# A change to a kernel

A Trainium2 kernel in raw Bass. Each change is traced through the code before it is run; then its result is given, and at the end why.

## The inputs

From the reference program:

~~~python
D_MODEL = 1024
BATCH = 1
SEQ = 128
DEPTH = 2
DEC_BATCH = 1
DEC_SEQ = 512
PAST_LEN = 128
GRID_W = 64
N_HEADS = 8
HEAD_DIM = 64
W_ATT = N_HEADS * HEAD_DIM
NA_ROWS = 8
NA_COLS = 16
NA_SPAN = 2 * NA_COLS
ROPE_BASE = 10000.0
Q_BLOCK = 128
W_CONV = 512
CONV_K = 31
W_POOL = 512
POOL_WINDOWS = (2, 4, 8, 16)
POOL_GROUP = W_POOL // len(POOL_WINDOWS)
W_SGU = 512
SGU_GROUPS = 4
SGU_GROUP_W = W_SGU // SGU_GROUPS
SGU_CHUNK = 128
N_BRANCH = 4
BRANCH_W = 512
N_EXPERTS = 16
EC_CAPACITY = 2
D_EXPERT = 1024
EPS = 1e-6
NEG_INF = -1e30
IN_SIZES = (W_ATT, W_ATT, W_ATT, 2 * W_CONV, W_POOL, W_SGU, W_SGU, N_BRANCH * D_MODEL)
D_IN = sum(IN_SIZES)
IN_SPLITS = tuple(int(s) for s in np.cumsum(IN_SIZES)[:-1])
kernel_name = "hybrid_diffusion_parallel_mixer_step"
_drawn_inputs = setup_inputs
def setup_inputs(seed: int = 0) -> dict:
    key = jax.random.key(seed)
    ks = iter(jax.random.split(key, 40))
    nrm = lambda shape, s: jax.random.normal(next(ks), shape, jnp.float32) * s
    D = D_MODEL
    return {
        'x_prompt': nrm((BATCH, SEQ, D), 1.0),
        'x_sample': nrm((DEC_BATCH, DEC_SEQ, D), 1.0),
        'cache_k': nrm((DEC_BATCH, DEPTH, N_HEADS, PAST_LEN, HEAD_DIM), 1.0),
        'cache_v': nrm((DEC_BATCH, DEPTH, N_HEADS, PAST_LEN, HEAD_DIM), 1.0),
        'c': nrm((DEC_BATCH, D), 1.0),
        'c_ctx': nrm((D,), 1.0),
        'w_ada': nrm((DEPTH, D, 6 * D), 0.5 * D ** -0.5),
        'b_ada': nrm((DEPTH, 6 * D), 0.02),
        'norm1_g': 1.0 + nrm((DEPTH, D), 0.02),
        'w_in': nrm((DEPTH, D, D_IN), D ** -0.5),
        'rpb': nrm((DEPTH, N_HEADS, 2 * NA_ROWS - 1, 2 * NA_COLS - 1), 0.1),
        'conv_w': nrm((DEPTH, CONV_K, W_CONV), CONV_K ** -0.5),
        'conv_b': nrm((DEPTH, W_CONV), 0.02),
        'conv_ln_g': 1.0 + nrm((DEPTH, W_CONV), 0.02),
        'conv_ln_b': nrm((DEPTH, W_CONV), 0.02),
        'pool_w': nrm((DEPTH, len(POOL_WINDOWS), POOL_GROUP, POOL_GROUP), POOL_GROUP ** -0.5),
        'pool_scale': 1.0 + nrm((DEPTH, W_POOL), 0.02),
        'sgu_ln_g': 1.0 + nrm((DEPTH, W_SGU), 0.02),
        'sgu_ln_b': nrm((DEPTH, W_SGU), 0.02),
        'sgu_w': nrm((DEPTH, SGU_GROUPS, SGU_CHUNK, SGU_CHUNK), SGU_CHUNK ** -0.5),
        'sgu_b': 1.0 + nrm((DEPTH, SGU_GROUPS, SGU_CHUNK), 0.02),
        'w_branch': nrm((DEPTH, N_BRANCH, BRANCH_W, D), BRANCH_W ** -0.5),
        'w_out': nrm((DEPTH, D, D), D ** -0.5),
        'norm2_g': 1.0 + nrm((DEPTH, D), 0.02),
        'w_router': nrm((DEPTH, D, N_EXPERTS), D ** -0.5),
        'w1': nrm((DEPTH, N_EXPERTS, D, D_EXPERT), D ** -0.5),
        'w3': nrm((DEPTH, N_EXPERTS, D, D_EXPERT), D ** -0.5),
        'w2': nrm((DEPTH, N_EXPERTS, D_EXPERT, D), D_EXPERT ** -0.5),
        'final_g': 1.0 + nrm((D,), 0.02),
    }
def setup_inputs(seed=0):
    import zlib
    import numpy as np
    out = dict(_drawn_inputs(seed))
    spreads = {}
    factors = {'cache_k': 3.915,
     'cache_v': 3.288,
     'norm1_g': 2.902,
     'rpb': 8.0,
     'conv_b': 7.116,
     'conv_ln_g': 8.0,
     'conv_ln_b': 21.395,
     'pool_scale': 8.0,
     'sgu_ln_g': 8.0,
     'sgu_ln_b': 8.0,
     'sgu_b': 8.0,
     'norm2_g': 6.863,
     'final_g': 7.448}
    for name, (base, spread) in spreads.items():
        noise = np.random.default_rng([zlib.crc32(name.encode()), seed]).standard_normal(out[name].shape)
        drawn = base * np.exp(spread * noise) if base else spread * noise
        out[name] = __import__('jax').numpy.asarray(drawn.astype(out[name].dtype))
    for name, factor in factors.items():
        out[name] = (out[name] * factor).astype(out[name].dtype)
    return out
~~~

## The kernel

This version passes the check below. Parts that the changes do not touch are left out, as marked.

~~~python
from contextlib import ExitStack
import numpy as np
import concourse.bass as bass
# ... lines 4 to 9 stand in the diff
P = 128
LAYERS = 2
D = 1024
KC = D // P
LAT, CTX = 512, 128
TOK = LAT + CTX
HALF = TOK // 2
TT = TOK // P
HEADS, HD = 8, 64
# ... lines 19 to 21 left out
BC = BW // P
# ... lines 23 to 27 left out
PLEN = PPAD + LAT + PPAD + CTX + PPAD
PCTX = PPAD + LAT + PPAD
NE = 16
CAPL, CAPC = 2 * LAT // NE, 2 * CTX // NE
CAP = CAPL + CAPC
HALVES = 2 * NE
# ... lines 34 to 44 left out
ADA_BLOCKS = 12
ADA_EARLY = (4, 4)
# ... lines 47 to 57 left out
HK = KC // 2
# ... lines 59 to 68 left out
EXP_BLOCKS = 6
FIRST_BLOCKS, LOOP_BLOCKS, LAST_BLOCKS = 4, 3 * (HALVES - 2), 2
STAGES = 4
SLOT_OF, FILL_OF, MIX_AT, EXP_AT, BLOCK_AT = [], [], [], [], [{}, {}]
# ... lines 73 to 103 left out
def staged_before(l, n):
# ... lines 105 to 111 stand in the diff
SQ_AT, ADD_AT, NORM_AT = {}, {}, {}
# ... lines 113 to 125 stand in the diff
    v_turned=5, v_tok=5, prob_pad=1, bias_built=24,
    s_done=20, s_ready=40, p_exp=40, p_norm=40, p_turned=40, pt_ready=40, o_done=20, o_ready=8,
    h_sum=4, h_third=1, sum_ready=104, gate_step=182, gate_copy=104, gate_sum=104, gate_sig=32, br_done=8, br_terms=12, br_sums=48, br_step=84, br_copy=48, br_sum=48, br_read=32, br_used=24, out_done=8, ctx_out_done=2, x_mixed=8, xc_mixed=2, ctx_squared=2, ctx_norm_sum=1, ctx_var=1, ctx_root=1, xc_norm=1, hc_act=4, hc_pool=4,
# ... lines 129 to 135 stand in the diff
        out[name] = at
        at += n
    return out, at
PAR, NPAR = _layout([("b_ada", 48), ("g1", KC), ("g2", KC), ("conv_b", BC), ("conv_g", BC),
# ... lines 140 to 148 left out
def step_kernel(nc, a):
    with ExitStack() as ctx:
        def sb(name, n):
            return ctx.enter_context(nc.sbuf_tensor(name, [P, n], F32))
        def sem(name):
            return ctx.enter_context(nc.semaphore(name))
        ring = sb("ring", SLOTS * 4096)
        region_x = sb("region_x", KC * TOK)
        hT = sb("hT", KC * TOK)
        region_m = sb("region_m", KC * TOK)
        region_b = sb("region_b", 3 * BC * TOK + BC * 656)
        region_r = sb("region_r", 7168)
# ... lines 161 to 163 left out
        sig = sb("sig", 2 * TOK)
        rstd = sb("rstd", 656)
# ... lines 166 to 169 left out
        PS = [ctx.enter_context(nc.psum_tensor(f"ps{i}", [P, 2, 512], F32)) for i in range(4)]
# ... lines 171 to 176 left out
        ones, ident, perm = con("ones", P), con("ident", P), con("perm", P)
        cosT, sinT = con("cos", LAT), con("sin", LAT)
        mod3 = mod[:, :].rearrange("p (c g) -> p c g", g=2)
        msc = mscale[:, :].rearrange("p (n k g) -> p n k g", n=2, g=2)
        sq2 = sq[:, :].rearrange("p (b t) -> p b t", b=2)
# ... lines 182 to 192 left out
        mod_next = sig[:, 0:96].rearrange("p (c g) -> p c g", g=2)
        ada_part = small[:, 80:112].rearrange("p (m g c) -> p m g c", m=4, g=4)
        zp = region_r[:, 0:4 * PLEN].rearrange("p (c t) -> p c t", c=BC)
        zp_flat = region_r[:, 0:4 * PLEN]
# ... lines 197 to 213 left out
        BK = BC // 2
# ... lines 215 to 244 left out
        ctx_sq = sig[:, 128:128 + KC * CTX].rearrange("p (k t) -> p k t", k=KC)
        nmax, rsum, rinv = small[:, 0:2], small[:, 2:4], small[:, 4:6]
        stats6 = small[:, 8:38].rearrange("p (t s) -> p t s", t=TT)
        stats2 = small[:, 38:48].rearrange("p (t s) -> p t s", t=TT)
# ... lines 249 to 258 stand in the diff
        HC = 4 * CAP
# ... lines 260 to 266 stand in the diff
        best_at = region_r[0:NE, 1408:1408 + CAP]
# ... lines 268 to 278 stand in the diff
        stage_in = [sem(f"stage_in{i}") for i in range(STAGES)]
        x_in = [sem("x_in0"), sem("x_in1")]
# ... lines 281 to 290 stand in the diff
            pool_d poolw_done pool_ready sgu_norm sgu_mixed sgu_ready turned roped
            v_turned v_tok prob_pad bias_built
            s_done s_ready p_exp p_norm p_turned pt_ready o_done o_ready
            h_sum h_third sum_ready gate_step gate_copy gate_sum gate_sig br_done br_terms br_sums br_step br_copy br_sum br_read br_used out_done ctx_out_done x_mixed xc_mixed ctx_squared ctx_norm_sum ctx_var ctx_root xc_norm hc_act hc_pool
# ... lines 295 to 301 stand in the diff
            n = {}
            def inc(ins, name=own, by=1):
                n[name] = n.get(name, 0) + by
                ins.then_inc(S[name], by)
                return n[name]
            def link(ins, name=own):
                eng.wait_ge(S[name], inc(ins, name))
            return link, inc
        def needs(eng, l):
            def need(name, n):
                eng.wait_ge(S[name], l * PER_LAYER[name] + n)
            return need
        @block.sync
        def _(sp):
# ... lines 316 to 324 left out
            for l in range(LAYERS):
# ... lines 326 to 338 left out
                for n, (name, p) in enumerate(MIX_ORDER[l]):
# ... lines 340 to 346 left out
                    if (l, n) == (0, 0):
                        sp.dma_start(first_block, a["w_conv0"]).then_inc(first_in, 16)
# ... lines 349 to 353 left out
                for n in range(SLOTS):
                    load(EXP_AT[l] + n, expert_block(n))
                need("h2_turned", TT)
                load_stage(SLOTS + 2)
# ... lines 358 to 369 stand in the diff
            sp.wait_ge(stored, 16 * KC)
            sp.wait_ge(kv_stored, 2 * 16 * LAYERS)
        @block.tensor
        def _(pe):
            pending = []
            def mm(*args, **kw):
                ins = pe.matmul(*args, **kw)
                if pending:
                    ins.then_inc(slot_used[pending.pop(0)], 1)
# ... lines 379 to 385 left out
            def columns(split):
                return ((0, 0, HALF), (1, HALF, TOK)) if split == "half" else ((0, 0, LAT), (1, LAT, TOK))
# ... lines 388 to 391 left out
            def norm_sum(key):
                if key[0] == "mix":
                    pe.wait_ge(S["square_used"], ADD_AT[key] + KC - 1)
                    mm(PS[2][:, 0, :], ones, rstd[:, 0:LAT], start=True, stop=True).then_inc(S["norm_sum"], 1)
                    return
                if key[1] == 0:
# ... lines 398 to 412 stand in the diff
                if k >= ACT_CHUNKS and where == "in":
                    pe.wait_ge(S["hc_ready"], (KC - ACT_CHUNKS) * l + k - ACT_CHUNKS + 1)
            def layer(l):
                need = needs(pe, l)
# ... lines 417 to 922 left out
                next_ada(("turn", 1), ("rows", 2), ("turn", 2), ("rows", 3), ("turn", 3))
# ... lines 924 to 931 stand in the diff
                        ins.then_inc(slot_used[pending.pop(0)], 1)
                    return ins
                def turn_rows(g, b=0):
                    if type(g) is int and g < 2:
                        pe.wait_ge(rows_in[0], l * (8 * NE) + 16)
                    else:
                        need("rows_split", g - 1)
                    for k in range(4):
# ... lines 940 to 952 stand in the diff
                        for k in range(KC):
                            for at in range(0, P, WCOLS):
                                z = (m, k, at) == (3, KC - 1, P - WCOLS)
                                ins = (pe.matmul if z else mm)(
# ... lines 957 to 959 left out
                    ins.then_inc(S[done], 1)
                    read(EXP_AT[l] + n)
                def expert_half(i, n, turns, second):
# ... lines 963 to 966 left out
                    if type(i) is not int or i:
                        need("xs_parked", i)
                    turn_rows(i + 2)
                    if type(i) is not int or i:
# ... lines 971 to 977 stand in the diff
                turn_rows(1, 1)
                expert_half(0, 0, 0, False)
# ... lines 980 to 1017 stand in the diff
        @block.scalar
        def _(sc):
# ... lines 1020 to 1022 left out
# ... lines 1023 to 1034 stand in the diff
                sc.activation(ap, ap, ACT.Sqrt).then_inc(S["root_ready"], 1)
            def modulate(l, norm, chunks=range(KC)):
                at = KC * NORM_AT["mix" if norm else "in", l]
                for k in chunks:
# ... lines 1039 to 1043 left out
                    sc.activation(h[:, k, 0:LAT], h[:, k, 0:LAT], ACT.Identity, scale=msc[:, norm, k, 0:1],
                                  bias=mod3[:, 24 * norm + k, 0:1]).then_inc(S["h_ready"], 1)
# ... lines 1046 to 1054 left out
            def layer(l):
# ... lines 1056 to 1073 left out
                def proj_in(q, between=None):
                    a_bank, c_bank, _, d_bank = proj_banks(q)
# ... lines 1076 to 1086 left out
                if l == 0:
# ... lines 1088 to 1093 left out
                    for n in range(4):
# ... lines 1095 to 1098 left out
                        if n == 1:
                            sc.dma_start(params[:, PAR_FIRST:], a["params"][0][:, PAR_FIRST:]).then_inc(S["params_in"], 16)
                            sc.dma_start(consts[:, CON_FIRST:], a["consts"][:, CON_FIRST:]).then_inc(consts_in, 16)
                else:
# ... lines 1103 to 1111 stand in the diff
                    ps = tile_of(name, 2 * (c % 2))
                    if c >= 2:
                        need("conv_in", 2 * (c - 1))
                    for b, t0, t1 in ((0, 0, LAT), (1, LAT, TOK)):
                        sc.activation(sig2[:, c % 2, t0:t1], ps[:, b, 0:t1 - t0], ACT.Sigmoid).then_inc(S["conv_sig"], 1)
                    ada_ps = PS[TILES.index(("ada", 4 + c // 2)) % 3]
                    if c in (1, 2):
# ... lines 1119 to 1125 stand in the diff
                        g, out = 2 * q + m, proj_tile(q, m)
                        sc.activation(zp[:, g, PPAD:PPAD + LAT], out[:, 0:LAT], ACT.Copy).then_inc(S["pool_in"], 1)
                        sc.activation(zp[:, g, PCTX:PCTX + CTX], out[:, LAT:TOK], ACT.Copy).then_inc(S["pool_in"], 1)
# ... lines 1129 to 1155 left out
                def conv_silu(c):
                    need("conv_norm", 2 + c + 1)
                    for t0, at, n in ((0, 0, LAT), (LAT, CCTX, CTX)):
                        last = sc.activation(br_conv[:, c, t0:t0 + n], br_conv[:, c, at:at + n], ACT.Silu,
                                             scale=par("conv_g", BC)[:, c:c + 1],
                                             bias=par("conv_beta", BC)[:, c:c + 1])
                    last.then_inc(S["conv_ready"], 1)
                def pool_out(g):
                    need("poolw_done", g + 1)
                    for b, t0, t1 in ((0, 0, LAT), (1, LAT, TOK)):
                        sc.activation(br_pool[:, g, t0:t1], PS[3][:, b, 0:t1 - t0], ACT.Copy,
                                      scale=par("pool_scale", BC)[:, g:g + 1]).then_inc(S["pool_ready"], 1)
# ... lines 1168 to 1314 left out
                def affinities_in(part):
                    need("aff_turned", part)
                    b, t0, t1 = ((0, 0, LAT), (1, LAT, TOK))[part - 1]
# ... lines 1318 to 1354 left out
                if l + 1 < LAYERS:
                    sc.dma_start(params[:, :], a["params"][l + 1]).then_inc(S["params_in"], 16)
                h_rows_out(2)
                next_ada(("turn", 0))
                exp_affinities(2)
                next_ada(("rows", 1))
                h_rows_out(3)
# ... lines 1362 to 1387 stand in the diff
                        sc.wait_ge(stage_in[at], 16 * (staged_before(l, n) + 1))
# ... lines 1389 to 1400 stand in the diff
        @block.vector
        def _(v):
            link, inc = linker(v, "dve_step")
            def add_square(key, k, n):
                v.wait_ge(S["squared"], SQ_AT[key] + k + 1)
                link(v.tensor_tensor(rstd[:, 0:n], rstd[:, 0:n], sq2[:, k % 2, 0:n], ALU.add), "square_used")
            def inverse_root(key, roots):
                v.wait_ge(S["norm_sum"], NORM_AT[key] + 1)
# ... lines 1409 to 1427 left out
            def modulation(l, norm, g, raw):
                n0, n1 = (0, 4 * ADA_EARLY[l]) if norm == 0 else (4 * ADA_EARLY[l], 48)
                v.wait_ge(S["mod_sum"], ADA_BLOCKS * l + n1 // 4)
                link(v.tensor_tensor(mod3[:, n0:n1, :], raw[:, n0:n1, :],
                                     par("b_ada", 48)[:, n0:n1].unsqueeze(2).broadcast_to([P, n1 - n0, 2]), ALU.add))
                link(v.scalar_tensor_tensor(msc[:, norm], mod3[:, 24 * norm + 8:24 * norm + 16, :], 1.0,
                                            par(g, KC).unsqueeze(2).broadcast_to([P, KC, 2]), ALU.add, ALU.mult),
                     "mod_ready")
            def layer(l):
# ... lines 1437 to 1449 left out
                def sum_tiles(q, step):
                    a_bank, c_bank, b_bank, _ = proj_banks(q)
# ... lines 1452 to 1733 left out
                def top(c, c0, t0, t1, cap):
# ... lines 1735 to 1748 left out
                for c in range(CAPL, CAP, 8):
                    top(c, CAPL, LAT, TOK, CAPC)
# ... lines 1751 to 1767 stand in the diff
                        return
                    at, slot = (n - SLOTS) % STAGES, SLOT_OF[EXP_AT[l] + n]
                    v.wait_ge(stage_in[at], 16 * (staged_before(l, n) + 1))
                    v.wait_ge(slot_used[slot], FILL_OF[EXP_AT[l] + n] + 1)
                    v.tensor_copy(ring[:, slot * 4096:(slot + 1) * 4096], stage[at]).then_inc(slot_loaded[slot], 16)
                v.sem_inc(S["y_copied"], 1)
                for g in range(2):
                    need("rows_turned", g + 1)
                    v.tensor_copy(flat(xs)[:, g * HC:(g + 1) * HC], PS[2][:, g, 0:HC]).then_inc(S["xs_ready"], 1)
                for i in range(HALVES):
                    e, half = divmod(i, 2)
                    need("rows_turned", i + 3)
# ... lines 1780 to 1788 stand in the diff
                        inc(v.tensor_tensor(sil[0], PS[0][:, 1, 0:HC], sil[0], ALU.mult), "b_used")
                    elif e < NE - 1:
                        need("xs_parked", i + 1)
                        v.tensor_copy(flat(xs), xs_next).then_inc(S["xs_ready"], 2)
# ... lines 1793 to 1796 left out
                    if half:
                        link(v.tensor_tensor(flat(act)[:, HC:2 * HC], PS[0][:, 1, 0:HC], sil[1], ALU.mult), "b_used")
                        v.tensor_copy(flat(act)[:, 0:HC], sil[0]).then_inc(S["act_ready"], 2)
                    if i == HALVES - 1:
# ... lines 1801 to 1819 stand in the diff
                layer(l)
            inverse_root(("in", LAYERS), 4 * LAYERS + 1)
            for k in range(KC):
                v.scalar_tensor_tensor(h[:, k, :], x[:, k, :], con("final_g", KC)[:, k:k + 1], rstd[:, 0:TOK],
                                       ALU.mult, ALU.mult).then_inc(out_ready, 1)
        @block.gpsimd
        def _(g):
            link, inc = linker(g, "pool_step")
            def ada_sum(l, n, raw):
                g.wait_ge(S["ada_part_in"], ADA_BLOCKS * l + n + 1)
# ... lines 1830 to 1838 left out
            def modulate_context(l, norm, chunks=range(KC)):
                at = KC * NORM_AT["mix" if norm else "in", l]
                for k in chunks:
# ... lines 1842 to 1845 left out
                    g.tensor_scalar(h[:, k, LAT:TOK], h[:, k, LAT:TOK], msc[:, norm, k, 1:2],
                                    mod3[:, 24 * norm + k, 1:2], ALU.mult, ALU.add).then_inc(S["hc_ready"], 1)
# ... lines 1848 to 1854 stand in the diff
                    ada_sum(l, n, mod3)
# ... lines 1856 to 1860 left out
                g.wait_ge(slot_used[SUM_SLOT], FILL_OF[at_sums] + 1)
# ... lines 1862 to 1892 left out
                def pool_chunk(c):
# ... lines 1894 to 1897 left out
                    for d in range(c + 1):
                        dst = (psum_a, psum_b)[d % 2]
# ... lines 1900 to 1984 left out
                for k in range(4, KC):
                    g.wait_ge(S["mod_ready"], mods(l, 1, k))
                    need("xc_norm", 1)
                    g.tensor_scalar(h[:, k, LAT:TOK], h[:, k, LAT:TOK], msc[:, 1, k, 1:2],
                                    mod3[:, 24 + k, 1:2], ALU.mult, ALU.add).then_inc(S["hc_pool"], 1)
                if l + 1 < LAYERS:
                    for n in range(ADA_EARLY[l + 1]):
# ... lines 1992 to 1998 stand in the diff
                    g.indirect_dma_start(out=xs_rows if e else xs_first, out_offset=None, in_=a["h_tok"],
                                         in_offset=bass.IndirectOffsetOnAxis(ap=slot_row[:, e:e + 1], axis=0))\
                        .then_inc(rows_in[e % 2], 16)
                def split_rows(n):
                    e = min(n, HALVES - 1) // 2
# ... lines 2004 to 2023 stand in the diff
                for i in range(HALVES):
                    n = i + 3
                    if n < HALVES + 2:
# ... lines 2027 to 2040 stand in the diff
    return [(pair, cb) for pair in range(PAIRS) for cb in (0, 1, 2, 3, None)]
# ... lines 2042 to 2049 left out
def _constants():
    half, nf = HD // 2, HD // 4
# ... lines 2052 to 2056 left out
    for part, pos in ((0, tok // GRID_W), (1, tok % GRID_W)):
        ang = (pos[:, None].astype(np.float32) * inv[None, :]).astype(np.float32)
        for s in range(2):
            rows = slice(part * half + s * nf, part * half + (s + 1) * nf)
# ... lines 2061 to 2067 left out
    for var, cb in enumerate((0, 1, 3)):
        col = cb * COLS + qcol
        start = np.clip(col - COLS // 2, 0, GRID_W - COLS)
        key = span_start(cb) + np.arange(32)
# ... lines 2072 to 2092 left out
def kernel(**inputs):
# ... lines 2094 to 2096 left out
    L = LAYERS
    tokens = np.concatenate([i["x_sample"][0], i["x_prompt"][0]], 0)
    w_in = i["w_in"]
    conv = w_in[:, :, 1536:2560].reshape(L, D, 2, BC, P)[:, :, ::-1].transpose(0, 1, 3, 2, 4).reshape(L, D, 1024)
# ... lines 2101 to 2104 left out
    at = {name: n for n, name in enumerate(PHASES)}
    gates = _blocks(w_in[:, :, 4096:], 2 * P).reshape(L, 4, 4, P, 2048)
# ... lines 2107 to 2122 left out
    row = lambda v: np.broadcast_to(v.reshape(L, 1, -1), (L, P, v[0].size))
# ... lines 2124 to 2142 left out
    arrays = {
        "x0": tokens.T.reshape(KC, P, TOK).transpose(1, 0, 2).reshape(P, -1),
        "cond": np.concatenate([np.stack([i["c"][0], i["c_ctx"]], -1).reshape(KC, P, 2).transpose(1, 0, 2)
# ... lines 2146 to 2152 stand in the diff
    arrays = {k: np.ascontiguousarray(v) for k, v in arrays.items()}
    nc = bacc.Bacc("TRN2", target_bir_lowering=False, num_devices=1)
    a = {k: nc.dram_tensor(f"in_{k}", v.shape, F32, kind="ExternalInput").ap() for k, v in arrays.items()}
# ... lines 2156 to 2164 stand in the diff
    r = run(nc, [{f"in_{k}": v for k, v in arrays.items()}], core_ids=[0]).results[0]
    y = r["out_y"].transpose(1, 0, 2).reshape(D, TOK).T
# ... lines 2167 to 2170 left out
~~~

## The check

Each version is built for the chip and then run in the instruction-level simulator with its race detector on. The run must end, and the outputs must be finite and agree with the reference within bounds. A version can fail by a data race, a semaphore race, a deadlock, NaN or inf, wrong values, a read of memory that it has not written, or a refusal by the build. The simulator fills memory that was never written with NaN and refuses most reads of bytes that still belong to an earlier tile.

## Change 1, to the kernel above

~~~diff
--- before.py
+++ after.py
@@ -4,6 +4,7 @@
 from concourse import mybir
 F32 = mybir.dt.float32
 U32 = mybir.dt.uint32
+I32 = mybir.dt.int32
 ALU = mybir.AluOpType
 ACT = mybir.ActivationFunctionType
 AX = mybir.AxisListType.X
@@ -105,7 +106,6 @@
     return l * -(-(EXP_BLOCKS * NE - SLOTS - (n - SLOTS) % STAGES) // STAGES) + (n - SLOTS) // STAGES
 def blocks_of(i):
     return [2 * i, 2 * i + 1, None] if i < 2 else [FIRST_BLOCKS + 3 * (i - 2) + b for b in range(3)]
-TAIL = [("A", k) for k in range(4)] + [("B", k) for k in range(4)] + [("AB", k) for k in range(4, KC)]
 def mods(l, norm, k):
     return k // 2 + 1 if (l, norm) == (0, 0) else 4 + 2 * l + norm
 SQUARES = [("in", 0), ("conv", 0), ("mix", 0), ("in", 1), ("conv", 1), ("mix", 1), ("in", 2)]
@@ -113,13 +113,14 @@
 _sq = _add = _norm = 0
 for _key in SQUARES:
     SQ_AT[_key], ADD_AT[_key] = _sq, _add
-    _sq += BC if _key[0] == "conv" else KC
-    _add += 3 if _key[0] == "conv" else 2 if _key[0] == "in" and _key[1] else KC - 1
+    _later = _key[0] == "in" and _key[1]
+    _sq += 0 if _later else BC if _key[0] == "conv" else KC
+    _add += 0 if _later else 3 if _key[0] == "conv" else KC - 1
     if _key[0] != "conv":
         NORM_AT[_key] = _norm
         _norm += 1
 PER_LAYER = dict(
-    x_stored=16, x_back=16, params_in=16, cache_in=32, ffn_zeroed=32, pads_zero=1,
+    x_stored=16, x_back=16, params_in=16, cache_in=32, pads_zero=1,
     tile_done=13, conv_sig=8, conv_in=8, pool_in=8, u_ready=4, zv_ready=5, q_in=8, k_in=8, v_in=8,
     conv_summed=1, conv_mean=1, conv_centred=8, conv_var=1, conv_norm=6, conv_ready=4,
     pool_d=4, poolw_done=4, pool_ready=8, sgu_norm=5, sgu_mixed=4, sgu_ready=4, turned=8, roped=8,
@@ -129,7 +130,7 @@
     logits=2, logit_rows=2, logit_turned=2, logit_sub=2, aff_exp=2, aff_ready=2, aff_turned=2, aff_copied=2,
     best_found=1, best_turned=1, slot_ready=1, h2_turned=5, h2_tok=5, h2_stored=80,
     rows_turned=34, rows_split=32, xs_parked=32, xs_ready=32, a_done=32, b_done=32, b_used=32, sil_ready=32, act_ready=32,
-    y_done=32, y_copied=33, y_turned=33, y_scaled=34, ffn_in0=16, ffn_in1=16, ffn_turned=12, ffn_added=24, half_added=3)
+    gates_wide=3, gates_in=3, index_ready=1, y_done=32, y_copied=33, y_scaled=32, y_added=15, x_ready=2, sq_act=4, sq_dve=4, sq_sum=2)
 def _layout(parts):
     at, out = 0, {}
     for name, n in parts:
@@ -249,10 +250,8 @@
         vroot = small[:, 48:53]
         merged = region_x[:, :].rearrange("p (k t) -> p k t", k=KC)
         h_tok = region_x[:, :].rearrange("p (t d) -> p t d", t=TT)
-        ffn_tok = h_tok
         xs_half = [region_b[0:CAP, b * 512:(b + 1) * 512] for b in range(2)]
         xs_first, xs_rows = region_b[0:CAP, 0:D], region_r[0:CAP, 640:640 + D]
-        y_tok = region_b[0:CAP, D:2 * D]
         affT = region_r[0:NE, 1664:2304]
         stage = [region_b[:, 2048:6144], region_b[:, 6144:10240], hT[:, 0:4096], region_x[:, 0:4096]]
         xs = region_r[:, 0:KC * CAP].rearrange("p (k c) -> p k c", k=KC)
@@ -260,7 +259,12 @@
         sil = [region_r[:, 3200 + b * HC:3200 + (b + 1) * HC] for b in range(2)]
         xs_next = region_r[:, 3840:3840 + KC * CAP]
         act = region_r[:, 4608:4608 + KC * CAP].rearrange("p (f c) -> p f c", f=KC)
-        yT = region_r[:, 5632:5632 + HC].rearrange("p (k c) -> p k c", k=4)
+        y_gated = [region_r[:, 1664:2304].rearrange("p (k c) -> p k c", k=KC),
+                   region_r[:, 2560:3200].rearrange("p (k c) -> p k c", k=KC)]
+        token_gates = region_b[:, 1024:1664].rearrange("p (k c) -> p k c", k=KC)
+        gates_wide = [hT[:, 4096:4576], hT[:, 4608:5088], region_x[:, 4096:4416]]
+        x_sq = region_x[:, :].rearrange("p (k t) -> p k t", k=KC)
+        index = rstd[0:NE, 176:256].bitcast(I32)
         logit_flat = region_r[:, 2560:3200]
         affW = region_r[0:NE, 640:1280]
         best = region_r[0:NE, 1280:1280 + CAP]
@@ -268,11 +272,7 @@
         aff = rstd[:, 0:80].rearrange("p (t e) -> p t e", t=TT)
         best_raw = region_r[0:NE, 1536:1536 + CAP].bitcast(U32)
         slot_gate = rstd[0:CAP, 80:80 + NE]
-        slot_half = rstd[0:CAP, 112:112 + 2 * NE].bitcast(U32)
         slot_row = rstd[0:CAP, 144:144 + NE].bitcast(U32)
-        last_at = rstd[0:CAP, 160:161]
-        token_no, place = region_r[0:CAP, 2560:3200], region_r[0:CAP, 1664:2304]
-        half_sum = sig[:, TOK:2 * TOK]
         rt_max, rt_sum = small[:, 56:61], small[:, 61:66]
         slot_loaded = [sem(f"slot_loaded{i}") for i in range(SLOTS)]
         slot_used = [sem(f"slot_used{i}") for i in range(SLOTS)]
@@ -281,10 +281,9 @@
         start_in, mod_in, consts_in, first_in = sem("start_in"), sem("mod_in"), sem("consts_in"), sem("first_in")
         cond_in, cond_ready = sem("cond_in"), sem("cond_ready")
         stored, kv_stored, bias_in = sem("stored"), sem("kv_stored"), sem("bias_in")
-        place_in, place_ready = sem("place_in"), sem("place_ready")
-        rows_in, rows_added = [sem("rows_in0"), sem("rows_in1")], [sem("rows_added0"), sem("rows_added1")]
+        rows_in = [sem("rows_in0"), sem("rows_in1")]
         out_ready = sem("out_ready")
-        names = """x_stored x_back params_in cache_in ffn_zeroed dve_step pool_step
+        names = """x_stored x_back params_in cache_in dve_step pool_step
             squared square_used norm_sum var_ready root_ready xr_ready h_ready hc_ready ada_rows ada_row_in ada_turned ada_part_in ada_half mod_sum mod_ready
             tile_done conv_sig conv_in pool_in u_ready zv_ready q_in k_in v_in
             pads_zero conv_summed conv_mean conv_centred conv_var conv_norm conv_ready
@@ -295,7 +294,7 @@
             logits logit_rows logit_turned logit_sub aff_exp aff_ready aff_turned aff_copied
             best_found best_turned slot_ready h2_turned h2_tok h2_stored
             rows_turned rows_split xs_parked xs_ready a_done b_done b_used sil_ready act_ready
-            y_done y_copied y_turned y_scaled ffn_in0 ffn_in1 ffn_turned ffn_added half_added""".split()
+            gates_wide gates_in index_ready y_done y_copied y_scaled y_added x_ready sq_act sq_dve sq_sum""".split()
         S = {n: sem(n) for n in names}
         block = ctx.enter_context(nc.Block())
         def linker(eng, own):
@@ -358,12 +357,6 @@
                 need("h2_stored", 16 * TT)
                 for n in range(SLOTS + 3, EXP_BLOCKS * NE):
                     load_stage(n)
-                last = EXP_AT[l] + EXP_BLOCKS * NE - 2
-                sp.wait_ge(slot_loaded[SLOT_OF[last]], 16 * (FILL_OF[last] + 1))
-                for half, each in enumerate((16 * (NE - 1), 16)):
-                    sp.wait_ge(rows_added[half], (l + 1) * each)
-                    sp.dma_start(ffn_tok[:, :, half * 512:(half + 1) * 512], a["ffn"][:, :, half * 512:(half + 1) * 512])\
-                        .then_inc(S[f"ffn_in{half}"], 16)
             for k in range(KC):
                 sp.wait_ge(out_ready, k + 1)
                 sp.dma_start(a["y"][:, k, :], h[:, k, :]).then_inc(stored, 16)
@@ -398,15 +391,12 @@
                     pe.wait_ge(S["square_used"], ADD_AT[key] + KC - 1)
                     over_partitions(PS[2], rstd, columns("half"), S["norm_sum"])
                     return
-                pe.wait_ge(S["half_added"], 3 * key[1])
-                for b, t0, t1 in columns("half"):
-                    pe.matmul(PS[1][:, b, 0:t1 - t0], ones, rstd[:, t0:t1], start=True, stop=False)
-                pe.wait_ge(S["square_used"], ADD_AT[key] + 2)
-                for b, t0, t1 in columns("half"):
-                    pe.matmul(PS[1][:, b, 0:t1 - t0], ones, half_sum[:, t0:t1], start=False, stop=False)
-                pe.wait_ge(S["squared"], SQ_AT[key] + KC)
-                for b, t0, t1 in columns("half"):
-                    last = pe.matmul(PS[1][:, b, 0:t1 - t0], ones, sq2[:, 1, t0:t1], start=False, stop=True)
+                need = needs(pe, key[1] - 1)
+                for step, (name, n, k) in enumerate((("sq_sum", 1, 4), ("sq_act", 3, 2), ("sq_sum", 2, 5), ("sq_act", 4, 3),
+                                                     ("sq_dve", 3, 6), ("sq_dve", 4, 7))):
+                    need(name, n)
+                    for b, t0, t1 in columns("half"):
+                        last = (pe.matmul if step else mm)(PS[1][:, b, 0:t1 - t0], ones, x_sq[:, k, t0:t1], start=step == 0, stop=step == 5)
                 last.then_inc(S["norm_sum"], 1)
             def h_chunk(where, l, k):
                 pe.wait_ge(S["h_ready"], KC * NORM_AT[where, l] + k + 1)
@@ -924,8 +914,17 @@
                 need("best_found", 1)
                 pe.transpose(PS[3][0:CAP, 0, 0:NE], best, ident[0:NE, 0:NE])
                 pe.transpose(PS[3][0:CAP, 0, NE:2 * NE], best_at, ident[0:NE, 0:NE]).then_inc(S["best_turned"], 1)
+                need("slot_ready", 1)
+                if l + 1 < LAYERS:
+                    pe.wait_ge(S["ada_part_in"], ADA_BLOCKS * (l + 1) + ADA_EARLY[l + 1])
+                for part, (ps, n) in enumerate(((PS[1][:, 1, :], 6), (PS[3][:, 0, :], 6), (PS[3][:, 1, :], 4))):
+                    for e in range(n):
+                        last = pe.matmul(ps[:, e * CAP:(e + 1) * CAP],
+                                         slot_gate[:, 6 * part + e:6 * part + e + 1].broadcast_to([CAP, P]),
+                                         ident[0:CAP, 0:CAP], start=True, stop=True)
+                    last.then_inc(S["gates_wide"], 1)
                 a_ps, b_ps = PS[0][:, 0, 0:HC], PS[0][:, 1, 0:HC]
-                y_ps, yt_ps = PS[1][:, 0, 0:HC], PS[3][:, 0, :]
+                y_ps = PS[1][:, 0, 0:HC]
                 def turn(*args):
                     ins = pe.transpose(*args)
                     if pending:
@@ -940,13 +939,6 @@
                         last = (pe.transpose if k == 3 else turn)(
                             PS[2][:, b, k * CAP:(k + 1) * CAP], xs_half[b][:, k * P:(k + 1) * P], ident[0:CAP, 0:CAP])
                     last.then_inc(S["rows_turned"], 1)
-                def turn_y(j):
-                    need("y_copied", j + 2)
-                    need("y_scaled", j + 2)
-                    for k in range(4):
-                        last = (pe.transpose if k == 3 else turn)(
-                            yt_ps[0:CAP, k * P:(k + 1) * P], yT[:, k, :], ident)
-                    last.then_inc(S["y_turned"], 1)
                 def expert_block(n, turns, ps, moving, done):
                     w = weights(EXP_AT[l] + n, turns)
                     for m in range(4):
@@ -971,7 +963,7 @@
                         need("b_used", i)
                     expert_block(n + 1, turns, b_ps, xs, "b_done")
                     if second:
-                        turn_y(i - 3)
+                        need("y_copied", i - 1)
                         need("act_ready", i - 1)
                         expert_block(n + 2, turns, y_ps, act, "y_done")
                 turn_rows(0, 0)
@@ -980,38 +972,12 @@
                 expert_half(1, 2, 0, False)
                 with pe.Fori(2, HALVES) as i:
                     expert_half(i, FIRST_BLOCKS, i - 2, True)
-                def tail(step):
-                    kind, k = TAIL[step]
-                    ps = PS[step % 2 * 2]
-                    if step >= 2:
-                        need("ffn_added", 2 * (step - 1))
-                    elif step:
-                        need("xs_parked", HALVES)
-                    else:
-                        need("b_used", HALVES)
-                    if "B" in kind:
-                        need("y_scaled", HALVES + 1 + k // 4)
-                        chunk = y_tok[:, k * P:(k + 1) * P]
-                        pe.wait_ge(place_ready, l + 1)
-                        for b, t0, t1 in columns("group"):
-                            last = pe.matmul(ps[:, b, 0:t1 - t0], chunk, place[:, t0:t1], start=True, stop=kind == "B")
-                    if "A" in kind:
-                        need(f"ffn_in{k // 4}", 16)
-                        for t in range(TT):
-                            out, rows = ps[:, t // 4, (t % 4) * P:(t % 4 + 1) * P], ffn_tok[:, t, k * P:(k + 1) * P]
-                            last = pe.transpose(out, rows, ident) if kind == "A" else \
-                                pe.matmul(out, rows, ident, start=False, stop=t >= 3)
-                    last.then_inc(S["ffn_turned"], 1)
                 for b in range(LAST_BLOCKS):
-                    turn_y(HALVES - 3 + b)
+                    need("y_copied", HALVES - 1 + b)
                     need("act_ready", HALVES)
                     expert_block(FIRST_BLOCKS + LOOP_BLOCKS + b, 0, y_ps, act, "y_done")
-                for step in range(len(TAIL)):
-                    if step == 2:
-                        turn_y(HALVES - 1)
-                    tail(step)
+                norm_sum(("in", l + 1))
                 assert not pending
-                norm_sum(("in", l + 1))
             pe.wait_ge(cond_ready, 1)
             for l in range(LAYERS):
                 layer(l)
@@ -1023,12 +989,9 @@
             sc.wait_ge(cond_in, 16)
             sc.activation(cond[:, :], cond[:, :], ACT.Silu).then_inc(cond_ready, 1)
             def square(key, k, src, n):
-                halves = key[0] == "in" and key[1]
-                if halves and k in (3, 5):
-                    sc.wait_ge(S["half_added"], 3 * (key[1] - 1) + (1 if k == 3 else 3))
-                elif k >= 7 if halves else k >= 3:
-                    sc.wait_ge(S["square_used"], ADD_AT[key] + (1 if halves else k - 2))
-                dst = half_sum[:, 0:n] if halves and k == 4 else sq2[:, k % 2, 0:n] if k else rstd[:, 0:n]
+                if k >= 3:
+                    sc.wait_ge(S["square_used"], ADD_AT[key] + k - 2)
+                dst = sq2[:, k % 2, 0:n] if k else rstd[:, 0:n]
                 sc.activation(dst, src, ACT.Square).then_inc(S["squared"], 1)
             def root(var, ap):
                 sc.wait_ge(S["var_ready"], var)
@@ -1103,9 +1066,6 @@
                     modulate(l, 0)
                 sc.dma_start(a["x_store"], region_m[:, :]).then_inc(S["x_stored"], 16)
                 need("pads_zero", 1)
-                for half in range(2):
-                    sc.dma_start(a["ffn"][:, :, half * 512:(half + 1) * 512], zp_flat[:, 0:2560].rearrange("p (t d) -> p t d", t=TT))\
-                        .then_inc(S["ffn_zeroed"], 16)
                 need("params_in", 16)
                 for c in range(BC):
                     name = f"conv{c // 2}"
@@ -1119,7 +1079,6 @@
                         ada_rows_beside(name, ada_ps)
                     if c in (1, 3):
                         ada_parts_beside(name, ada_ps)
-                need("ffn_zeroed", 32)
                 for q in (0, 1):
                     proj_in(q, (lambda: ada_parts_beside("pool", PS[2])) if q % 2 else None)
                     for m in range(2):
@@ -1362,26 +1321,16 @@
                 affinities_in(2)
                 h_rows_out(4)
                 next_ada(("turn", 1), ("rows", 2), ("turn", 2), ("rows", 3), ("turn", 3))
-                need("logit_turned", 2)
-                sc.dma_start(token_no, a["token_no"]).then_inc(place_in, 16)
-                def scale_y(j):
-                    e, half = divmod(j, 2)
-                    need("y_turned", j + 2)
-                    if (e, half) == (NE - 1, 1):
-                        sc.wait_ge(rows_added[1], 16 * (l + 1))
-                    elif e:
-                        sc.wait_ge(rows_added[0], l * (16 * (NE - 1)) + 16 * e)
-                    sc.activation(y_tok[:, half * 512:(half + 1) * 512], PS[3][0:CAP, 0, :], ACT.Copy,
-                                  scale=slot_gate[:, e:e + 1]).then_inc(S["y_scaled"], 1)
-                need("slot_ready", 1)
-                sc.sem_inc(S["y_scaled"], 2)
+                for part, (ps, n) in enumerate(((PS[1][:, 1, :], 6), (PS[3][:, 0, :], 6), (PS[3][:, 1, :], 4))):
+                    need("gates_wide", part + 1)
+                    if part == 2:
+                        need("h2_stored", 16 * TT)
+                    sc.activation(gates_wide[part][:, 0:n * CAP], ps[:, 0:n * CAP], ACT.Copy).then_inc(S["gates_in"], 1)
                 for i in range(HALVES):
                     need("a_done", i + 1)
                     if i >= 2:
                         need("act_ready", i // 2 * 2)
                     sc.activation(sil[i % 2], PS[0][:, 0, 0:HC], ACT.Silu).then_inc(S["sil_ready"], 1)
-                    if i >= 3:
-                        scale_y(i - 3)
                     n = (blocks_of(i)[2] or 0) + SLOTS
                     if SLOTS < n < EXP_BLOCKS * NE:
                         at, slot = (n - SLOTS) % STAGES, SLOT_OF[EXP_AT[l] + n]
@@ -1389,12 +1338,9 @@
                         sc.wait_ge(slot_used[slot], FILL_OF[EXP_AT[l] + n] + 1)
                         sc.activation(ring[:, slot * 4096:(slot + 1) * 4096], stage[at], ACT.Copy)\
                             .then_inc(slot_loaded[slot], 16)
-                for j in range(HALVES - 3, HALVES):
-                    scale_y(j)
-                need("y_scaled", HALVES + 2)
-                for k in range(KC):
-                    need("ffn_added", 2 * (k + 5))
-                    square(("in", l + 1), k, x[:, k, :], TOK)
+                need("x_ready", 2)
+                for k in range(4):
+                    sc.activation(x_sq[:, k, :], x[:, k, :], ACT.Square).then_inc(S["sq_act"], 1)
                 root(3 * l + 4, rstd[:, 0:TOK])
             for l in range(LAYERS):
                 layer(l)
@@ -1751,17 +1697,26 @@
                 link(v.tensor_copy(best_at[:, 0:CAPL], best_raw[:, 0:CAPL]))
                 link(v.tensor_scalar(best_at[:, CAPL:CAP], best_raw[:, CAPL:CAP], float(LAT), None, ALU.add), "best_found")
                 need("best_turned", 1)
-                for half in range(2):
-                    link(v.tensor_scalar(slot_half.rearrange("p (e b) -> p e b", b=2)[:, :, half],
-                                         PS[3][0:CAP, 0, NE:2 * NE], 2.0, float(half), ALU.mult, ALU.add))
                 link(v.tensor_copy(slot_row, PS[3][0:CAP, 0, NE:2 * NE]))
-                v.tensor_copy(last_at, PS[3][0:CAP, 0, 2 * NE - 1:2 * NE])
                 link(v.tensor_copy(slot_gate, PS[3][0:CAP, 0, 0:NE]), "slot_ready")
                 flat = lambda t: t.rearrange("p k c -> p (k c)")
+                link(v.tensor_copy(index, best_at), "index_ready")
+                for g, (c0, c1) in enumerate(((0, CAPL), (CAPL, CAP))):
+                    link(v.tensor_copy(token_gates[:, :, c0:c1],
+                                       mod3[:, 40:48, g:g + 1].broadcast_to([P, KC, c1 - c0])))
                 def copy_y(j):
+                    e, half = divmod(j, 2)
+                    rows = slice(4 * half, 4 * half + 4)
                     need("y_done", j + 1)
-                    need("y_turned", j + 1)
-                    v.tensor_copy(flat(yT), PS[1][:, 0, 0:HC]).then_inc(S["y_copied"], 1)
+                    if j == 0:
+                        need("gates_in", 3)
+                    if e >= 2:
+                        need("y_added", e - 1)
+                    gates = gates_wide[e // 6][:, e % 6 * CAP:(e % 6 + 1) * CAP]
+                    link(v.tensor_tensor(y_gated[e % 2][:, rows, :], PS[1][:, 0, 0:HC].rearrange("p (k c) -> p k c", k=4),
+                                         gates.unsqueeze(1).broadcast_to([P, 4, CAP]), ALU.mult), "y_copied")
+                    v.tensor_tensor(y_gated[e % 2][:, rows, :], y_gated[e % 2][:, rows, :], token_gates[:, rows, :],
+                                    ALU.mult).then_inc(S["y_scaled"], 1)
                 def to_ring(m):
                     n = m + SLOTS
                     if n >= EXP_BLOCKS * NE:
@@ -1780,9 +1735,6 @@
                     v.tensor_copy(xs_next[:, half * HC:(half + 1) * HC], PS[2][:, 0, 0:HC]).then_inc(S["xs_parked"], 1)
                     w1, w3, w2 = blocks_of(i)
                     to_ring(w1)
-                    if i == 3:
-                        v.wait_ge(place_in, 16 * (l + 1))
-                        v.tensor_scalar(place, token_no, last_at, None, ALU.is_equal).then_inc(place_ready, 1)
                     need("b_done", i + 1)
                     need("sil_ready", i + 1)
                     if half == 0:
@@ -1801,19 +1753,20 @@
                         to_ring(w3)
                 copy_y(HALVES - 2)
                 copy_y(HALVES - 1)
-                def add_later_square(k):
-                    v.wait_ge(S["squared"], SQ_AT["in", l + 1] + k + 1)
-                    link(v.tensor_tensor(half_sum, half_sum, sq2[:, k % 2, 0:TOK], ALU.add), "square_used")
-                for step, (kind, k) in enumerate(TAIL):
-                    need("ffn_turned", step + 1)
-                    for g, (b, t0, t1) in enumerate(((0, 0, LAT), (1, LAT, TOK))):
-                        link(v.scalar_tensor_tensor(x[:, k, t0:t1], PS[step % 2 * 2][:, b, 0:t1 - t0],
-                                                    mod3[:, 40 + k, g:g + 1], x[:, k, t0:t1], ALU.mult, ALU.add), "ffn_added")
-                    if step == 7 and l + 1 < LAYERS:
-                        v.wait_ge(S["params_in"], 16 * (l + 2))
-                        modulation(l + 1, 0, "g1", mod_next)
-                    if k >= 6:
-                        add_later_square(k - 1)
+                need("y_scaled", HALVES)
+                need("y_added", NE - 1)
+                add_slots(nc, v, mybir.EngineType.DVE, index, NE - 1, x, y_gated, CAP // 2, CAP).then_inc(S["x_ready"], 1)
+                if l + 1 < LAYERS:
+                    v.wait_ge(S["params_in"], 16 * (l + 2))
+                    modulation(l + 1, 0, "g1", mod_next)
+                need("x_ready", 2)
+                for k in (4, 5):
+                    link(v.tensor_tensor(x_sq[:, k, :], x[:, k, :], x[:, k, :], ALU.mult), "sq_dve")
+                for k in (4, 5):
+                    need("sq_act", k - 3)
+                    v.tensor_tensor(x_sq[:, k, :], x_sq[:, k, :], x_sq[:, k - 4, :], ALU.add).then_inc(S["sq_sum"], 1)
+                for k in (6, 7):
+                    v.tensor_tensor(x_sq[:, k, :], x[:, k, :], x[:, k, :], ALU.mult).then_inc(S["sq_dve"], 1)
                 if l + 1 < LAYERS:
                     normalise(("in", l + 1), 4 * l + 5)
             for l in range(LAYERS):
@@ -1848,7 +1801,7 @@
             def layer(l):
                 need = needs(g, l)
                 if l:
-                    g.wait_ge(S["ffn_turned"], l * PER_LAYER["ffn_turned"])
+                    g.wait_ge(S["x_ready"], l * PER_LAYER["x_ready"])
                 link(g.memset(ypad, 0.0))
                 g.memset(zp, 0.0).then_inc(S["pads_zero"], 1)
                 for n in range(ADA_EARLY[0] if l == 0 else 0):
@@ -1992,7 +1945,7 @@
                         ada_sum(l + 1, n, mod_next)
                 need("slot_ready", 1)
                 need("h2_stored", 16 * TT)
-                need("ffn_zeroed", 32)
+                need("index_ready", 1)
                 def fetch_rows(e):
                     if e > 1:
                         need("rows_split", 2 * e - 2)
@@ -2004,20 +1957,13 @@
                     g.wait_ge(rows_in[e % 2], l * (8 * NE) + 16 * (e // 2 + 1))
                     need("rows_turned", n if n > 2 else 1)
                     g.tensor_copy(xs_half[0], xs_rows[:, n % 2 * 512:(n % 2 + 1) * 512]).then_inc(S["rows_split"], 1)
-                def add_rows(j):
-                    e, half = divmod(j, 2)
-                    if e < NE - 2:
-                        if half:
-                            need("y_scaled", j + 3)
-                            g.indirect_dma_start(out=a["ffn_tok"], in_=y_tok, in_offset=None, compute_op=ALU.add,
-                                                 out_offset=bass.IndirectOffsetOnAxis(ap=slot_row[:, e:e + 1], axis=0))\
-                                .then_inc(rows_added[0], 16)
-                        return
-                    need("y_scaled", j + 3)
-                    g.indirect_dma_start(out=a["ffn_rows"], in_=y_tok[:, half * 512:(half + 1) * 512], in_offset=None,
-                                         compute_op=ALU.add,
-                                         out_offset=bass.IndirectOffsetOnAxis(ap=slot_half[:, j:j + 1], axis=0))\
-                        .then_inc(rows_added[half], 16)
+                def add_rows(e):
+                    need("y_scaled", 2 * e + 2)
+                    if e:
+                        need("y_added", e)
+                    last = e == NE - 1
+                    ins = add_slots(nc, g, mybir.EngineType.Pool, index, e, x, y_gated, 0, CAP // 2 if last else CAP)
+                    ins.then_inc(S["x_ready" if last else "y_added"], 1)
                 fetch_rows(0)
                 fetch_rows(1)
                 split_rows(2)
@@ -2027,14 +1973,20 @@
                         split_rows(n)
                         if n % 2 and n // 2 + 1 < NE:
                             fetch_rows(n // 2 + 1)
-                    if i >= 3:
-                        add_rows(i - 3)
-                add_rows(HALVES - 3)
-                for k in range(1, 4):
-                    g.wait_ge(S["squared"], SQ_AT["in", l + 1] + k + 1)
-                    link(g.tensor_tensor(rstd[:, 0:TOK], rstd[:, 0:TOK], sq2[:, k % 2, 0:TOK], ALU.add), "half_added")
+                    if i >= 3 and i % 2:
+                        add_rows((i - 3) // 2)
+                add_rows(NE - 1)
             for l in range(LAYERS):
                 layer(l)
+def add_slots(nc, eng, which, index, e, x, y_gated, c0, c1):
+    for c in range(c0, c1, 8):
+        _, at = nc.values_load_multi_w_load_instructions(
+            index[e:e + 1, c:c + 8], engines=(which,), min_val=0, max_val=TOK - 1,
+            skip_runtime_bounds_check_because="top-k places are columns of a row of TOK")
+        for n in range(8):
+            token = x[:, :, bass.ds(at[n], 1)]
+            last = eng.tensor_tensor(token, token, y_gated[e % 2][:, :, c + n:c + n + 1], ALU.add)
+    return last
 def span_start(cb):
     return min(max(cb * COLS - COLS // 2, 0), GRID_W - 2 * COLS)
 def attention_units():
@@ -2146,7 +2098,6 @@
                                 .reshape(P, -1), np.zeros((P, 30), np.float32)], 1),
         "consts": consts, "params": params, "bias": bias,
         "w_conv0": weight_block(0, "conv0", 0), "w_mix0": w_mix[0], "w_mix1": w_mix[1], "w_ada": w_ada, "w_pair": w_pair, "w_exp": w_exp, "w_first": w_first, "w_last": w_last,
-        "token_no": np.broadcast_to(np.arange(TOK, dtype=np.float32), (CAP, TOK)),
         "ck": i["cache_k"][0].reshape(L, PAIRS, 2, P, HD).transpose(0, 2, 4, 1, 3).reshape(L, P, PAIRS, P),
         "cv": i["cache_v"][0].transpose(0, 2, 1, 3).reshape(L, P, BW),
     }
@@ -2156,9 +2107,6 @@
     a["x_store"] = nc.dram_tensor("x_store", (P, KC * TOK), F32, kind="Internal").ap()
     a["h_rows"] = nc.dram_tensor("h_rows", (2 * TOK, D // 2), F32, kind="Internal").ap()
     a["h_tok"] = a["h_rows"].rearrange("(t b) d -> t (b d)", b=2)
-    a["ffn_rows"] = nc.dram_tensor("ffn_rows", (2 * TOK, D // 2), F32, kind="Internal").ap()
-    a["ffn_tok"] = a["ffn_rows"].rearrange("(t b) d -> t (b d)", b=2)
-    a["ffn"] = a["ffn_rows"].rearrange("(t p b) d -> p t (b d)", p=P, b=2)
     for name, shape in (("y", (P, KC, TOK)), ("new_k", (L, P, PAIRS, CTX)), ("new_v", (L, CTX, BW))):
         a[name] = nc.dram_tensor(f"out_{name}", shape, F32, kind="ExternalOutput").ap()
     step_kernel(nc, a)
~~~

### Trace

1. Hunks in diff order.
- `I32` is added; `TAIL` goes. `_sq`/`_add` give 0 for later "in" keys.
- `PER_LAYER` drops the ffn names and sets `gates_wide=3, gates_in=3, index_ready=1, y_copied=33, y_scaled=32, y_added=15, x_ready=2, sq_act=4, sq_dve=4, sq_sum=2`.
- Buffers: `ffn_tok`, `y_tok`, `yT`, `slot_half`, `last_at`, `token_no`, `place` and `half_sum` go. `y_gated` (region_r 1664:2304, 2560:3200), `token_gates` (region_b 1024:1664), `gates_wide` (hT 4096:4576, 4608:5088, region_x 4096:4416), `x_sq` (region_x) and `index` (rstd 176:256) come in.
- Sync: the DRAM accumulator reads go.
- PE: 16 gate matmuls into PS[1] bank 1 and both PS[3] banks; `turn_y` and `tail` go; `norm_sum` reads `x_sq`.
- Scalar: zeroing and `scale_y` go; gate copies and four squares come in.
- Vector: `index`, `token_gates`, a two-step `copy_y`, half of the last `add_slots`, and the square work.
- Pool: `add_rows` adds straight into `x`.

2. Space and layout. CAPL = 64, CAPC = 16, CAP = 80, HC = 320, KC*CAP = 640. In region_r, xs is 0:640, xs_rows 640:1664, y_gated[0] 1664:2304, y_gated[1] 2560:3200, sil 3200:3840, xs_next 3840:4480, act 4608:5248. None overlap. `index` sits at rstd 176:256 beside slot_row 144:160 and slot_gate 80:96, also disjoint. token_gates ends at 1664, below stage[0] at 2048.

3. Is `best_at` (region_r 1408:1488) overwritten before `index` copies it? `fetch_rows(1)` writes xs_rows over it, but Pool first executes `need("index_ready", 1)`, and the copy carries that increment. Ordered.

4. Gate matmuls. Can they overwrite the best transposes in PS[3] bank 0? PE waits for `slot_ready`, raised by the last DVE read of that bank; the slot_row copy before it is linked. The widths are 6*80 = 480, 480 and 320 columns, each at most 512. Each matmul is complete alone with start=True, so cleared bits lose no sum. The stationary operand is slot_gate broadcast to [80,128] and the moving one is the identity, giving gate[c] on every partition. Scalar's part 2 writes region_x 4096:4416 over h_tok only after `h2_stored` 80. `ada_part_in` is required at 12+4 = 16 for l=0, and Scalar issues its `next_ada` calls before the gate copies, so no cycle shows.

5. Expert adds. Pool's `add_rows(e)` waits for y_scaled 2e+2 and y_added e. For e=0 that is 2 and none; for e=7, 16 and 7; for e=15, 32 and 15. y_added rises for e=0..14, which is 15. `copy_y` for e=2 needs y_added 1, so the add of e=0 has read y_gated[0]; for e=15 it needs 14, so e=13 is done. In the last expert Pool takes slots 0:40 and DVE 40:80. Top-k places of one row are distinct tokens, so the two sides touch different columns. x_ready totals 2. The bodies of the register loads and of `top` are not printed in full.

6. Is the in-place second step of `copy_y` ordered behind its first? The lines are `link(v.tensor_tensor(y_gated[e % 2][:, rows, :], PS[1]..., ALU.mult), "y_copied")` and then `v.tensor_tensor(y_gated[e % 2][:, rows, :], y_gated[e % 2][:, rows, :], token_gates...)`. The second reads every byte the first writes. `link` does `eng.wait_ge(S[name], inc(ins, name))`, and `inc` returns the Python counter `n[name]`.

7. That counter counts only calls through `inc`. A retained line runs before the first copy: `v.sem_inc(S["y_copied"], 1)`. It raises the semaphore but leaves `n["y_copied"]` unset. By hand, layer 0:
- After sem_inc: semaphore 1, counter 0.
- j=0: the first multiply will take the semaphore to 2; the counter becomes 1; the wait is >= 1, already met.
- j=1: the semaphore rests at 2 before it; the counter becomes 2; the wait is >= 2, already met.
- j=31: the semaphore is 32 before it; the wait is >= 32, already met.
In layer 1 the second sem_inc makes the lag 2: the semaphore is 34 before j=0 and the wait is 33. No wait ever covers the multiply just issued.

8. Does anything else order the pair? No instruction stands between them. `need("y_done")`, `need("gates_in")` and `need("y_added")` all precede the first multiply. In the old code the bare increment did no harm, because `copy_y` was a single copy with no linked reader on DVE. The Trainium skill's VectorE page states that the DRAIN does not make a same-engine read-after-write safe when no semaphore separates two consecutive DVE operations; the tail of the writer's output can be read stale. So y_gated has an unordered read after write, and an unordered overwrite.

9. The cross-engine uses of the same count are sound. PE needs y_copied i-1 before block i: at i=2 that is 1, for a PS[1] that holds no y product yet; at i=3 it is 2, which is copy j=0. The final tail block needs 32, which is copy j=30. The bare increment suits PE's numbering and defeats only the link.

10. `sq_dve` has a like form. k=4 and 5 go through `link`, while k=6 and 7 use a bare `.then_inc`. Layer 0 waits for 1 and 2, which is right. Layer 1 starts at semaphore 4 and waits for 3 and 4, both already met, so `x_sq[:, 4, :]` is read by the add without a wait on its write. The intervening `need("sq_act", ...)` concerns Scalar's work. This is a second unordered pair, later in time.

11. PE's norm sum: chunks 4 (4+0), 2, 5 (5+1), 3, 6 and 7 cover all eight, and start/stop fall on steps 0 and 5. The sum is arithmetically complete. Removed waits: `place_in`, `rows_added` and `ffn_in*` go with their buffers. Pool's start of layer 1 now waits for x_ready 2, after all reads of y_gated.

12. Weighing. The fault met first is `copy_y(0)` in layer 0: its linked wait is satisfied by the earlier `sem_inc`, so the second multiply is not ordered behind the first. It stands on every schedule. The `sq_dve` lag in layer 1 is the same kind and later. No deadlock or illegal operand shows in the printed lines. The expectation is that the race detector reports a data race on y_gated between two DVE instructions.

Verdict before the run: it fails with a data race (chance of passing: 5 in 100).

### Result

The version failed with a data race.

~~~text
RaceCondition: Single-core race (core 0)
READ(region_r) without proper synchronization with prior op WRITE(region_r) which is DVE instruction #811, but this READ is only synchronized with DVE instructions through #806.
Prior Instruction I-11719 : DVE TensorTensor wait:S[gates_in]>=3 out=[dt.float32@region_r_set+1664:[[7168, 128], [1, 320]]] in=[dt.float32@ps1_set:[[1024, 128], [1, 320]], dt.float32@hT_set+4096:[[5120, 128], [0, 4], [1, 80]]] op=AluOpType.mult  update:S[y_copied]++1
Current Instruction I-11721 : DVE TensorTensor wait:S[y_copied]>=1 out=[dt.float32@region_r_set+1664:[[7168, 128], [1, 320]]] in=[dt.float32@region_r_set+1664:[[7168, 128], [1, 320]], dt.float32@region_b_set+1024:[[10304, 128], [1, 320]]] op=AluOpType.mult  update:S[y_scaled]++1
~~~

## Trying a fix

Step 7 found this fault. I-11719, the first multiply of `copy_y(0)`, takes `y_copied` from 1 to 2, while I-11721 waits only for 1, so its read of region_r+1664 is unordered. Step 10's `sq_dve` lag is the same slip and is mended too.

~~~diff
--- before.py
+++ after.py
@@ -1714,6 +1714,7 @@
                         need("y_added", e - 1)
                     gates = gates_wide[e // 6][:, e % 6 * CAP:(e % 6 + 1) * CAP]
-                    link(v.tensor_tensor(y_gated[e % 2][:, rows, :], PS[1][:, 0, 0:HC].rearrange("p (k c) -> p k c", k=4),
-                                         gates.unsqueeze(1).broadcast_to([P, 4, CAP]), ALU.mult), "y_copied")
+                    inc(v.tensor_tensor(y_gated[e % 2][:, rows, :], PS[1][:, 0, 0:HC].rearrange("p (k c) -> p k c", k=4),
+                                        gates.unsqueeze(1).broadcast_to([P, 4, CAP]), ALU.mult), "y_copied")
+                    need("y_copied", j + 2)
                     v.tensor_tensor(y_gated[e % 2][:, rows, :], y_gated[e % 2][:, rows, :], token_gates[:, rows, :],
                                     ALU.mult).then_inc(S["y_scaled"], 1)
@@ -1767,5 +1768,5 @@
                     v.tensor_tensor(x_sq[:, k, :], x_sq[:, k, :], x_sq[:, k - 4, :], ALU.add).then_inc(S["sq_sum"], 1)
                 for k in (6, 7):
-                    v.tensor_tensor(x_sq[:, k, :], x[:, k, :], x[:, k, :], ALU.mult).then_inc(S["sq_dve"], 1)
+                    inc(v.tensor_tensor(x_sq[:, k, :], x[:, k, :], x[:, k, :], ALU.mult), "sq_dve")
                 if l + 1 < LAYERS:
                     normalise(("in", l + 1), 4 * l + 5)
~~~

The wait becomes 33*l + j + 2, exactly the count after the multiply of copy j, with the bare increment included: 2 for j=0 and 33 for j=31 in layer 0. `sq_dve` now counts four per layer on both sides, so layer 1 waits for 5 and 6. No semaphore total changes and no wait exceeds its supply. The remaining risk is a hidden second fault, chiefly in the token adds at register-held columns. Chance of passing: 77 in 100.

The patched version passed the check.

The patched version passed; it was not run on a chip. The run confirms the two hunks together and tests neither alone, so the `sq_dve` hunk rests on the count. The patch cures the fault: `need("y_copied", j + 2)` is met only once the multiply just issued has ended. It gives up no part of the change, and adds no wait beyond those that the two `link` calls were meant to make.

## Why change 1 failed

The rule that decides the case is the message's: a DVE read needs synchronization with the DVE write before it, and a wait on a count gives it only where that count cannot be reached without this write. The VectorE page agrees that the DRAIN does not make such a read safe. Its measured stale cases are a `[P,1]` scalar operand and a copy of the writer's tail. Here the reader starts at the head of the same 320 columns, and nothing was run on a chip, so harm on a chip is unclear.

The trace in hindsight. The verdict was right, and steps 6 and 7 decided it; the printed wait bears out the layer 0 value, while the lag of two in layer 1 rests on the count.

Step 10's second fault follows from the code, but the failing run stopped before it, so no run shows it. In the patched version the `sq_dve` counter takes in all four increments of a layer. Step 5 leaves the register loads and `top` partly to unprinted lines; the patched version passed with both as they stand.

To carry over. When a helper derives its wait from its own Python count, list every increment of that semaphore that bypasses the helper, a retained `sem_inc` or a bare `.then_inc` alike, and compare the awaited value with the semaphore's value before the producer, in each layer.
